# A change to a kernel

A Trainium2 kernel in raw Bass. Each change is traced through the code before it is run; then its result is given, and at the end why.

## The inputs

From the reference program:

~~~python
D_MODEL = 2048
BATCH = 1
SEQ = 256
DEPTH = 1
D_MIX = D_MODEL
SB_HEAD_DIM = 64
SB_WIDTH = D_MIX // 4
SB_HEADS = SB_WIDTH // SB_HEAD_DIM
SSM_WIDTH = D_MIX // 4
SSM_GROUP_CH = 16
SSM_GROUPS = SSM_WIDTH // SSM_GROUP_CH
SSM_STATE = 64
DIFF_WIDTH = D_MIX - SB_WIDTH - SSM_WIDTH
DIFF_HEAD_DIM = 64
DIFF_V_DIM = 2 * DIFF_HEAD_DIM
DIFF_HEADS = DIFF_WIDTH // DIFF_V_DIM
IN_COLS = 3 * SB_WIDTH + SSM_WIDTH + 3 * DIFF_WIDTH
N_GROUPS = 4
EXPERTS_PER_GROUP = 8
N_EXPERTS = N_GROUPS * EXPERTS_PER_GROUP
TOP_K_IN_GROUP = 2
D_EXPERT = D_MODEL // 4
Q_BLOCK = 128
EPS = 1e-6
kernel_name = 'hybrid_sb_s5_diffattn_hmoe'
~~~

The reference program's inputs, by name, type and shape:

~~~text
x: float32 [1, 256, 2048]
norm_mix_g: float32 [1, 2048]
w_in: float32 [1, 2048, 5120]
sb_norm_g: float32 [1, 512]
ssm_lam_re: float32 [1, 32, 64]
ssm_lam_im: float32 [1, 32, 64]
ssm_b_re: float32 [1, 32, 64, 16]
ssm_b_im: float32 [1, 32, 64, 16]
ssm_c_re: float32 [1, 32, 16, 64]
ssm_c_im: float32 [1, 32, 16, 64]
ssm_d: float32 [1, 32, 16]
ssm_log_dt: float32 [1, 32]
ssm_w_glu: float32 [1, 512, 512]
ssm_b_glu: float32 [1, 512]
ssm_norm_g: float32 [1, 512]
diff_lq1: float32 [1, 64]
diff_lk1: float32 [1, 64]
diff_lq2: float32 [1, 64]
diff_lk2: float32 [1, 64]
diff_subln_g: float32 [1, 128]
w_out: float32 [1, 2048, 2048]
norm_ffn_g: float32 [1, 2048]
router_group_w: float32 [1, 2048, 4]
router_group_b: float32 [1, 4]
router_expert_w: float32 [1, 4, 2048, 8]
router_expert_b: float32 [1, 4, 8]
expert_w1: float32 [1, 32, 2048, 512]
expert_w3: float32 [1, 32, 2048, 512]
expert_w2: float32 [1, 32, 512, 2048]
final_norm_g: float32 [2048]
~~~

## The kernel

This version passes the check below. Parts that the changes do not touch are left out, as marked.

~~~python
import concourse.bass as bass
from concourse import mybir
from contextlib import ExitStack
import math
D = 2048
T = 256
P = 128
TB = T // P
DC = D // P
SBW = D // 4
SBH = SBW // 64
SSW = D // 4
SG, SN, SC = SSW // 16, 64, 16
ST = SG * SN // P
# ... lines 15 to 21 left out
LAM_INIT = 0.8 - 0.6 * math.exp(-0.3 * 0)
QSCALE = 64 ** -0.5
NEG = -1e30
UW = 4096
SLOTS_A = 2
# ... lines 27 to 46 left out
UNITS_A = 2 * NB + len(OUT_UNITS)
ROWS = 8 * UNITS_A
BUFS = 4
def rows_done(part):
    return 2 * (part + 1)
DF_ROWS = (0, 5, 10, 15, 20)
# ... lines 53 to 63 stand in the diff
P_DF = P_SBN + 2
P_DFN = P_DF + 14
def build(nc, x, norm_mix_g, w_in, sb_norm_g, lam_re, lam_im, b_re, b_im, c_re, c_im, ssm_d, log_dt,
# ... lines 67 to 76 left out
    with ctx:
        def sb(name, shape, dt=F):
            return ctx.enter_context(nc.sbuf_tensor(name, shape, dt))
        def sem(name):
            return ctx.enter_context(nc.semaphore(name))
        ring4_at = -(-nc.sbuf_base // 32) * 32
        ring4 = sb("ring4", [P, 4 * UW])
        reg_e = sb("reg_e", [P, 2 * UW])
        reg_x = sb("reg_x", [P, TB * D])
        reg_t_at = -(-nc.sbuf_base // 32) * 32
        reg_t = sb("reg_t", [P, DC * T])
        reg_y_at = -(-nc.sbuf_base // 32) * 32
        reg_y = sb("reg_y", [P, DC * T])
        R = mybir.dt.float32r
        act_hi = nc.alloc_sbuf_tensor_at("act_hi", [P, DC, T], R, offset=reg_t_at)
        act_x = ring4[:, 2 * UW:3 * UW].rearrange("p (c t) -> p c t", t=T)
        act_lo = nc.alloc_sbuf_tensor_at("act_lo", [P, DC, T], R, offset=ring4_at + 4 * 2 * UW)
        w_hi = nc.alloc_sbuf_tensor_at("w_hi", [P, BUFS, 512], R, offset=ring4_at + 4 * 3 * UW)
        w_lo = nc.alloc_sbuf_tensor_at("w_lo", [P, BUFS, 512], R, offset=ring4_at + 4 * (3 * UW + BUFS * 512))
# ... lines 96 to 98 left out
        reg_d = sb("reg_d", [P, 8192])
# ... lines 100 to 112 left out
        def unit(s):
            return slot(s).rearrange("p (c n) -> p c n", n=512)
# ... lines 115 to 118 left out
        xt = v3(reg_x[:, :], D)
# ... lines 120 to 125 left out
        ph = reg_e[:, :].rearrange("p (k j t) -> p k j t", k=2, t=T)
# ... lines 127 to 155 left out
        ident = sb("ident", [P, P])
# ... lines 157 to 168 left out
        prow = sb("prow", [DC, 4, P])
# ... lines 170 to 173 left out
        spar = reg_s[0:ST, 1024:1024 + 3 * P].rearrange("p (k n) -> p k n", n=P)
        sw = sb("sw", [P, 24, ST])
        scol = sw[:, 19:24, :]
        dt2 = sb("dt2", [ST, 2])
        ki = sb("ki", [P, ST], I32)
        crT = sb("crT", [P, 2, ST, 32])
# ... lines 180 to 183 left out
        rw = sb("rw", [P, DC, 4 + NE])
        rbias = sb("rbias", [P, 4 + NE])
        g_rows = sb("g_rows", [P, DC])
# ... lines 187 to 192 left out
        pj, at = psb[0:4], psb[4:8]
        df_p0 = [at[r][:, 0:P] for r in range(2)]
        df_p1 = [at[r][:, P:3 * P] for r in range(2)]
        def out_bank(o, b):
            return (pj[b], pj[2 + b], at[2 + b], pj[b])[o]
# ... lines 198 to 203 stand in the diff
        slot_free = sem("slot_free")
        x_in = [sem(f"x_in{i}") for i in range(2)]
        lam_in = sem("lam_in")
# ... lines 207 to 218 left out
        vchain = sem("vchain")
# ... lines 220 to 228 left out
        x_hi = sem("x_hi")
        x_lo = sem("x_lo")
        tr_done = sem("tr_done")
        tr_evac = sem("tr_evac")
        pT_done = sem("pT_done")
# ... lines 234 to 239 stand in the diff
        cT_done = sem("cT_done")
        c_ready = sem("c_ready")
        pj_evac = sem("pj_evac")
# ... lines 243 to 358 left out
        h_sq_t = reg_s[:, 0:2048].rearrange("p (k b n) -> p k b n", k=2, b=TB)
        def h_columns(b, k):
            return xt[:, b, 512 * k:512 * k + 512].rearrange("p (q c) -> p c q", c=DC)
# ... lines 362 to 366 left out
        def combined(extra, b, c):
            return (extra + (ITERS - 1)) * 8 + FIN_ORDER.index((b, c)) + 2
        w_in_u = w_in.rearrange("l (c p) n -> p (l c) n", p=P)
        w_out_u = w_out.rearrange("l (c p) n -> p (l c) n", p=P)
        x_v = x.rearrange("o (b p) d -> p (o b) d", p=P)
        out_v = out.rearrange("o (b p) d -> p (o b) d", p=P)
        w1_v = e_w1.rearrange("l e (p h c) n -> p (l e) h c n", h=2, p=P)
        w3_v = e_w3.rearrange("l e (p h c) n -> p (l e) h c n", h=2, p=P)
# ... lines 375 to 385 stand in the diff
                sp.dma_start(prow[4 * i:4 * i + 4, 2, :], r.rearrange("l (c p) -> (l c) p", p=P)).then_inc(par_in, 16)
            sp.dma_start(prow[12:16, 2, :], ssm_d.rearrange("l (q g) c -> (l q) (g c)", q=4)).then_inc(par_in, 16)
            sp.dma_start(prow[0:1, 3, :], subln_g).then_inc(par_in, 16)
            def later_parameters():
                for k, (cn, c) in enumerate(((cnat, c_re), (cnat2, c_im))):
                    cv = c.rearrange("l (q g) c n -> (l g c) q n", q=4)
                    for d in range(2):
                        sp.dma_start(cn[:, :, d, :], cv).then_inc(c_in, 16)
                for i, r in enumerate((lq1, lk1, lq2, lk2)):
                    sp.dma_start(lamv[:, i, :], r.broadcast_to([P, 64])).then_inc(lq_in, 16)
                for k in range(NG):
                    sp.dma_start(rw[:, :, NG + EPG * k:NG + EPG * (k + 1)],
                                 re_w[:, k].rearrange("l (c p) e -> p (l c) e", p=P)).then_inc(rw_in, 16)
                sp.dma_start(rw[:, :, 0:NG], rg_w.rearrange("l (c p) e -> p (l c) e", p=P)).then_inc(rw_in, 16)
                sp.dma_start(g_rows[:, :], norm_ffn_g.rearrange("l (p c) -> p (l c)", p=P)).then_inc(gr_in, 16)
                sp.dma_start(rbias[:, 0:NG], rg_b.broadcast_to([P, NG])).then_inc(rw_in, 16)
                sp.dma_start(rbias[:, NG:], re_b.rearrange("l g e -> l (g e)").broadcast_to([P, NE])).then_inc(rw_in, 16)
            for n in range(UNITS_A):
                s = n % SLOTS_A
                if n < 2 * NB:
                    c0 = BLOCKS[n // 2][2]
                    src = w_in_u[:, 8 * (n % 2):8 * (n % 2) + 8, c0:c0 + 512]
                else:
# ... lines 409 to 418 stand in the diff
                    sp.dma_start(dst[:, 4:8, :], src[:, 4:8, :]).then_inc(ring_in[s], 16)
                else:
                    sp.dma_start(dst, src).then_inc(ring_in[s], 16)
                if n == 1:
                    later_parameters()
                if n == 12:
                    sp.wait_ge(sy_used, ST)
                    for b in range(TB):
                        sp.dma_start(xt[:, b, :], x_v[:, b, :]).then_inc(x2_in, 16)
            def item(n_, e):
                for k in range(6):
                    s = slot_of(k)
                    sp.wait_ge(slot_free, n_ * 6 + k + 1)
                    w = (w1_v, w3_v, w2_v)[k // 2]
                    src = w[:, ds(e, 1), k % 2, :, :]
                    sp.dma_start(unit(s) if k < 4 else unit2(s), src.rearrange("p e c n -> p (e c) n")).then_inc(ring_in[s], 16)
            item(0, 0)
            sp.wait_ge(rk_ready, 1)
            with sp.Fori(1, NE) as e:
                item(sp.value_load(c_int[0:1, ds(e, 1)], min_val=1, max_val=ITEMS - 1), e)
            sp.wait_ge(slot_free, (sp.value_load(n_extra[0:1, 0:1], min_val=1, max_val=EXTRA - 1) + NE) * 6 + 1)
            sp.dma_start(fg, final_g.unsqueeze(0).broadcast_to([P, D])).then_inc(fg_in, 16)
            parts = [(1, 0, 2), (1, 2, 4), (0, 0, 2), (0, 2, 3), (0, 3, 4)]
            for b, c0, c1 in parts:
                sp.wait_ge(f_out, 4 * (1 - b) + c1)
                w = slice(512 * c0, 512 * c1)
                sp.dma_start(out_v[:, b, w], xt[:, b, w]).then_inc(f_st, 16)
            sp.wait_ge(f_st, 16 * len(parts))
        @block.gpsimd
        def _(g):
            n = [0]
            def link(ins):
                n[0] += 1
                ins.then_inc(gchain, 1)
                g.wait_ge(gchain, n[0])
            G = nc.gpsimd
            link(G.memset(ident[:], 0.0))
            pick_ident = G.affine_select(out=ident[:, :], in_=ident[:, :], compare_op=ALU.not_equal, fill=1.0, base=0,
                                         pattern=[[-1, P]], channel_multiplier=1)
            pick_ident.then_inc(cst, 1)
            for t, val in ((ones, 1.0), (tri_neg, -1.0), (ones_neg, -1.0), (ident_b, 0.0), (ones_b, 1.0),
                           (before_b, 1.0), (mask_b, 0.0), (smask_b, 0.0), (stack2, 0.0), (cmask, 1.0)):
                last = G.memset(t[:], val)
            link(last)
            def pick(t, pattern, base, cm, op, fill):
                return G.affine_select(out=t, in_=t, compare_op=op, fill=fill, base=base, pattern=pattern,
# ... lines 465 to 474 left out
            link(G.iota(iota_i, [[1, SLOT]], base=0, channel_multiplier=0))
            G.tensor_copy(iota_s[:, :], iota_i).then_inc(cst, 1)
            G.memset(bnat[:, :, :, :], 0.0).then_inc(b_zero, 1)
            g.wait_ge(b_zero, 1)
            g.wait_ge(w0_in, 16)
            for k, b in enumerate((b_re, b_im)):
                bv = b.rearrange("l (j h) n c -> (l h) n j c", h=2)
                for h in range(2):
# ... lines 483 to 506 stand in the diff
            def item_landed(e):
                for k in range(6):
                    s = slot_of(k)
                    base = 16 * (UNITS_A // SLOTS_A) if s < SLOTS_A else 0
# ... lines 511 to 517 left out
        def _(a):
            A = nc.scalar
            cp = ACT.Copy
# ... lines 521 to 523 left out
            a.wait_ge(x_in[0], 16)
            A.activation(x_sqr[:, 0, :], xt[:, 0, :], ACT.Square, accum_out=rmsc[:, 0:1]).then_inc(xsum, 1)
            a.wait_ge(x_in[1], 16)
            A.activation(x_sqr[:, 1, 0:half], xt[:, 1, 0:half], ACT.Square, accum_out=rmsc[:, 14:15]).then_inc(xsum, 1)
# ... lines 528 to 530 left out
            A.activation(pcol[:, 0:49], at[2][:, 0:49], cp).then_inc(pT_evac, 1)
            a.wait_ge(rms_mm, 1)
            A.activation(rms_b, at[3][:, T:2 * T], cp).then_inc(rms_row, 1)
            row = [R0]
            def highs(done):
                while row[0] < min(done + BUFS, ROWS):
                    i = row[0]
                    u, c = i // 8, i % 8
                    if c == 0:
                        a.wait_ge(ring_in[u % SLOTS_A], 16 * (u // SLOTS_A + 1))
                    if i - R0 >= BUFS:
                        a.wait_ge(row_used, i - BUFS + 1)
                    A.activation(w_hi[:, i % BUFS, :], unit(u % SLOTS_A)[:, c, :], cp).then_inc(row_hi, 1)
                    row[0] += 1
            def evac(n_):
                kind, i, _c = BLOCKS[n_]
                highs(16 * (n_ + 1))
                a.wait_ge(row_used, 16 * (n_ + 1))
                for k in range(2):
                    src = pj[2 * (n_ % 2) + k]
                    if kind == "u":
                        last = A.activation(uT[:, 2 * k:2 * k + 2, :], v3(src[:, :], T), cp)
                    elif kind in ("sbq", "dfq"):
                        q = sq if kind == "sbq" else dq
                        last = A.activation(q[:, 4 * i + 2 * k:4 * i + 2 * k + 2, :], v3(src[:, :], T), cp, scale=QSCALE)
                    elif kind in ("sbk", "dfk"):
                        kt = sk if kind == "sbk" else dk
                        last = A.activation(kt[:, 4 * i + 2 * k:4 * i + 2 * k + 2, :], v3(src[:, :], T), cp)
                    elif kind == "sbv":
                        last = A.activation(sv[:, k, :], src[:, :], cp)
                    else:
                        last = A.activation(dv[:, k, 512 * i:512 * i + 512], src[:, :], cp)
                last.then_inc(pj_evac, 1)
            evac(0)
            a.wait_ge(tr_done, DC // 2)
            a.wait_ge(xsum, 3)
            a.wait_ge(bT_done, 8)
            for i in range(2):
                A.activation(bT[:, :, i:4:2, :], at[2 + i][:, :].rearrange("p (k q n) -> p k q n", k=2, n=P), cp).then_inc(bT_evac, 1)
            def decay(p):
                if p == 0:
                    a.wait_ge(s_decay, 1)
                    a.wait_ge(c_ready, 1)
                if p >= 2:
                    a.wait_ge(s_scan, p - 1)
                for i in range(2):
                    j = 2 * p + i
                    last = A.activation(s_rr[p % 2][:, i, 1:T], ones[:, 0:1].broadcast_to([P, T - 1]), cp, scale=scol[:, 0, j:j + 1])
# ... lines 579 to 594 stand in the diff
            a.dma_start(glu_w[:, :, :], w_glu.rearrange("l (c p) n -> p (l c) n", p=P)).then_inc(glu_in, 16)
            for q in range(4):
# ... lines 597 to 599 left out
            highs(rows_done(P_GLU))
# ... lines 601 to 604 left out
            highs(rows_done(P_GLU + 2))
            a.wait_ge(glu_y, 1)
            A.activation(nrm_sq[:, :, :], yT[:, 4:8, :], ACT.Square).then_inc(nsq, 1)
            highs(rows_done(P_SB))
            a.wait_ge(nsum, 1)
            A.activation(rstd_t, at[2][:, 0:T], ACT.Sqrt, scale=1.0 / SSW, bias=lam_s[:, 6:7]).then_inc(nrt, 1)
            for hp in range(SBH // 2):
                p = P_SB + 3 * hp
                highs(rows_done(p))
                a.wait_ge(z_done, hp + 1)
                for k in range(2):
                    A.activation(sp_a[:, k, :], at[k][:, 0:384], ACT.Abs).then_inc(z_abs, 1)
                a.wait_ge(z_abs, 6 * hp + 2)
                if hp == 0:
                    a.wait_ge(nrt, 1)
                A.activation(sp_e[:, :, :], sp_a[:, :, :], ACT.Exp, scale=-1.0).then_inc(z_abs, 2)
                a.wait_ge(z_abs, 6 * hp + 4)
                A.activation(sp_a[:, :, :], sp_e[:, :, :], ACT.Ln, bias=1.0).then_inc(z_abs, 2)
                highs(rows_done(p + 2))
                a.wait_ge(z_cum, hp + 1)
                if hp:
                    a.wait_ge(sbo_done, hp)
                for k in range(2):
                    last = A.activation(sb_w[:, k, :], at[k][:, 0:384], ACT.Exp)
                last.then_inc(z_w, 1)
# ... lines 630 to 636 stand in the diff
            a.wait_ge(sbo_evac, SBH // 2)
            A.activation(nrm_sq[:, :, :], yT[:, 0:4, :], ACT.Square).then_inc(nsq, 1)
            highs(rows_done(P_SBN))
            a.wait_ge(nsum, 2)
            A.activation(rstd_t, at[3][:, 0:T], ACT.Sqrt, scale=1.0 / SBW, bias=lam_s[:, 6:7]).then_inc(nrt, 1)
# ... lines 642 to 650 left out
            def df_copy(h):
                a.wait_ge(d_pv, h + 1)
                A.activation(yT[:, 8 + h, :], at[3][:, (h % 2) * T:(h % 2) * T + T], cp).then_inc(d_y, 1)
# ... lines 654 to 656 left out
            def df_roots(k):
                a.wait_ge(nsum, 3 + k)
                a.wait_ge(ny, 2 + k)
                for i in range(2):
                    last = A.activation(df_rt[:, 512 * i:512 * i + 512], at[i][:, :], ACT.Sqrt, scale=1.0 / P, bias=lam_s[:, 6:7])
                last.then_inc(nrt, 1)
            def y_high(k):
                a.wait_ge(row_used, 16 * (NB - 1) + 4 * k + 4)
                a.wait_ge(ny, (2, 1, 3, 4)[k])
                A.activation(act_hi[:, 4 * k:4 * k + 4, :], yT[:, 4 * k:4 * k + 4, :], cp).then_inc(y_hi, 1)
            for h in range(4):
                highs(rows_done(P_DF + 3 * h))
# ... lines 669 to 675 stand in the diff
            highs(rows_done(P_DFN))
            df_roots(0)
            y_high(0)
            highs(16 * NB - 8)
            y_high(1)
            highs(16 * NB - 4)
            y_high(2)
            evac(9)
            for h in range(4, DFH):
                highs(rows_out(0) + DF_ROWS[h - 4])
                df_exp(h)
                highs(rows_out(0) + DF_ROWS[h - 3])
                df_copy(h)
            df_squares(1)
            highs(rows_out(0) + DF_SUMS)
            df_roots(1)
            highs(rows_out(0) + DF_SUMS + 6)
            y_high(3)
            def h_squares(k):
                a.wait_ge(h_add, TB * (k + 1))
# ... lines 696 to 698 left out
                for b in range(TB):
                    last = A.activation(h_sq_t[:, k % 2, b, :], xt[:, b, w], ACT.Square, accum_out=fin[:, 4 * b + k:4 * b + k + 1])
                last.then_inc(h_sq, 1)
            def h_high(k):
                for b in range(TB):
                    A.activation(h_hi[:, b, :, 32 * k:32 * k + 32], h_columns(b, k), cp).then_inc(hp_hi, 1)
            def h_evac(n_):
                a.wait_ge(tr_done, DC // 2 + n_ + 1)
                for k in range(2):
                    c = 2 * n_ + k
                    last = A.activation(h_T[:, c, :], pj[2 + n_ % 2][:, k * T:(k + 1) * T], cp, scale=g_ffn[:, c:c + 1])
# ... lines 710 to 730 left out
            A.activation(ident_r[:, :], ident[:, :], cp).then_inc(id_r, 1)
# ... lines 732 to 739 left out
            def a_up(g_, n_, q):
# ... lines 741 to 743 left out
                A.activation(v3(a1, P), psb[0][:, :].rearrange("p (q f) -> p f q", f=EC), cp,
                             scale=g_slot[:, q, 0:1]).then_inc(e_a1, 1)
            def a_down(i_, n_, q):
                a.wait_ge(e_dn, n_ + 1)
                a.wait_ge(e_comb, i_ * 8 + 1)
                for k in range(4):
                    if k == 2:
                        a.wait_ge(slot_free, used(n_, 6))
                    A.activation(y_hi_t[64 * q:64 * q + 64, 512 * k:512 * k + 512],
                                 psb[3 + k // 2][64 * (k % 2):64 * (k % 2) + 64, :], cp).then_inc(e_yhi, 1)
# ... lines 754 to 776 left out
            for c in range(4):
                A.activation(psb[FIN_BANK[1, c]][:, :], xt[:, 1, 512 * c:512 * c + 512], cp).then_inc(f_resa, 1)
# ... lines 779 to 788 left out
        def _(v):
            V = nc.vector
            n = [0]
            def link(ins):
                n[0] += 1
                ins.then_inc(vchain, 1)
                v.wait_ge(vchain, n[0])
            MAGIC = 1.5 * 2.0 ** 23
            def exp_rows(dst, src, k, f, t, kint):
                link(V.tensor_scalar(dst, src, -87.0, 88.0, ALU.max, ALU.min))
                src = dst
                link(V.tensor_scalar(t, src, 1.0 / math.log(2.0), MAGIC, ALU.mult, ALU.add))
                link(V.tensor_scalar(k, t, MAGIC, -126.0, ALU.subtract, ALU.max))
                link(V.tensor_scalar(k, k, 127.0, None, ALU.min))
                link(V.scalar_tensor_tensor(f, k, -0.693359375, src, ALU.mult, ALU.add))
                link(V.scalar_tensor_tensor(f, k, 2.12194440054690583e-4, f, ALU.mult, ALU.add))
                link(V.tensor_scalar(t, f, 1.0 / 5040, None, ALU.mult))
                for c in (1.0 / 720, 1.0 / 120, 1.0 / 24, 1.0 / 6, 0.5, 1.0):
                    link(V.scalar_tensor_tensor(t, t, c, f, ALU.add, ALU.mult))
# ... lines 808 to 813 stand in the diff
                                   accum_out=rmsc[:, 15:16]).then_inc(xsum, 1)
            v.wait_ge(xsum, 3)
# ... lines 816 to 819 left out
            v.wait_ge(rstd_s, 2)
            v.wait_ge(cst, 1)
# ... lines 822 to 870 stand in the diff
            link(V.tensor_scalar(R(9), R(9), 1.0, None, ALU.add))
            link(V.tensor_tensor(R(10), R(8), R(8), ALU.mult))
# ... lines 873 to 880 left out
            link(V.tensor_scalar(R(10), R(10), 1.0, None, ALU.subtract))
# ... lines 882 to 887 left out
            link(V.tensor_tensor(R(16), R(16), R(17), ALU.subtract))
# ... lines 889 to 893 left out
            def c_gains():
                v.wait_ge(cT_done, 2)
                fre = scol[:, 3, :].unsqueeze(2).broadcast_to([P, ST, 32])
                fim = scol[:, 4, :].unsqueeze(2).broadcast_to([P, ST, 32])
                cr = at[0][:, :].rearrange("p (j c) -> p j c", c=32)
                ci = at[1][:, :].rearrange("p (j c) -> p j c", c=32)
                tc1 = reg_d[:, 0:512].rearrange("p (j c) -> p j c", c=32)
                tc2 = reg_d[:, 512:1024].rearrange("p (j c) -> p j c", c=32)
                for o, (f0, f1, op, sg) in enumerate(((fre, fim, ALU.subtract, 1.0), (fim, fre, ALU.add, -1.0))):
# ... lines 903 to 909 left out
                    v.wait_ge(c_ready, o + 1)
            v.wait_ge(k_zero, 1)
# ... lines 912 to 974 stand in the diff
                                       ALU.mult, ALU.add).then_inc(sy_evac, 1)
            for p in range(ST // 2):
# ... lines 977 to 997 left out
            for hp in range(SBH // 2):
                v.wait_ge(z_abs, 6 * hp + 6)
                if hp:
                    v.wait_ge(z_cum, hp)
# ... lines 1002 to 1006 left out
            link(V.tensor_tensor(lam_s[:, 4:5], lam_s[:, 2:3], lam_s[:, 3:4], ALU.subtract))
# ... lines 1008 to 1024 left out
            def df_diff(h):
# ... lines 1026 to 1034 left out
                V.scalar_tensor_tensor(df_a[:, P:3 * P], df_p1[0], ri[:, 2:3], df_t[:, P:3 * P],
                                       ALU.mult, ALU.subtract).then_inc(d_a, 1)
# ... lines 1037 to 1040 left out
            def y_low(k):
                v.wait_ge(y_hi, k + 1)
                w = slice(4 * k, 4 * k + 4)
                V.tensor_tensor(act_lo[:, w, :], yT[:, w, :], act_hi[:, w, :], ALU.subtract).then_inc(y_lo, 1)
# ... lines 1045 to 1063 left out
            def h_low(k):
                v.wait_ge(hp_hi, TB * (k + 1))
                for b in range(TB):
                    V.tensor_tensor(h_lo[:, b, :, 32 * k:32 * k + 32], h_columns(b, k), h_hi[:, b, :, 32 * k:32 * k + 32],
                                    ALU.subtract).then_inc(hp_lo, 1)
            v.wait_ge(x2_in, 16 * TB)
            for k in range(4):
                v.wait_ge(row_used, rows_out((5, 5, 6, 8)[k]))
                for b in range(TB):
                    w = slice(512 * k, 512 * k + 512)
                    V.tensor_tensor(xt[:, b, w], out_bank(k, b)[:, :], xt[:, b, w], ALU.add).then_inc(h_add, 1)
                if k:
                    h_low(k - 1)
            v.wait_ge(tr_done, DC)
# ... lines 1078 to 1145 left out
            def step(ins, g_, k):
                ins.then_inc(sel_step, 1)
# ... lines 1148 to 1166 left out
            def first_items():
                V.tensor_copy(c_int, x_c)
                V.tensor_scalar(n_extra, x_e[:, NE - 1:NE], float(NE), 1.0, ALU.subtract, ALU.max).then_inc(rk_ready, 1)
# ... lines 1170 to 1199 left out
            def v_gather(g_, nq, banks=BANKS, ms=range(DC // 2)):
                w = nq * SLOT
                for m in ms:
                    v.wait_ge(e_gath, g_ * 8 + m + 1)
                    V.tensor_tensor(xeT[m // 4][:, 2 * (m % 4):2 * (m % 4) + 2, 0:w],
                                    v3(psb[banks[m % 3]][:, :], QG * SLOT)[:, :, 0:w],
                                    g_rows[:, 2 * m:2 * m + 2].unsqueeze(2).broadcast_to([P, 2, w]), ALU.mult).then_inc(e_gev, 1)
# ... lines 1207 to 1218 left out
            def v_down(n_, q):
                for k in range(4):
                    v.wait_ge(e_yhi, n_ * 4 + k + 1)
                    w = slice(512 * k, 512 * k + 512)
                    V.tensor_tensor(y_lo_t[64 * q:64 * q + 64, w], psb[3 + k // 2][64 * (k % 2):64 * (k % 2) + 64, :],
                                    y_hi_t[64 * q:64 * q + 64, w], ALU.subtract).then_inc(e_ylo, 1)
            def v_add(i_, ks):
                for k in ks:
# ... lines 1227 to 1229 left out
                    V.tensor_tensor(xt[:, b, w], psb[6 + k % 2][:, :], xt[:, b, w], ALU.add).then_inc(e_acc, 1)
# ... lines 1231 to 1290 left out
            def v_residual(c):
                V.tensor_copy(psb[FIN_BANK[0, c]][:, :], xt[:, 0, 512 * c:512 * c + 512]).then_inc(f_resv, 1)
# ... lines 1293 to 1295 left out
            for k in range(4):
                v.wait_ge(e_yhi, n_last * 4 + k + 1)
                w = slice(512 * k, 512 * k + 512)
                V.tensor_tensor(y_lo_t[64:128, w], psb[3 + k // 2][64 * (k % 2):64 * (k % 2) + 64, :], y_hi_t[64:128, w],
                                ALU.subtract).then_inc(e_ylo, 1)
# ... lines 1301 to 1311 left out
            def f_scale(b):
                for c in range(4):
                    w = slice(512 * c, 512 * c + 512)
                    V.scalar_tensor_tensor(xt[:, b, w], psb[FIN_BANK[b, c]][:, :], rmsc[:, 6 + b:7 + b], fg[:, w],
# ... lines 1316 to 1322 left out
        def _(pe):
            M = nc.tensor.matmul
            TR = nc.tensor.transpose
            pe.wait_ge(cst, 1)
            def x_transposes(m, b):
                for k2 in range(2):
# ... lines 1329 to 1334 stand in the diff
            pe.wait_ge(x_in[1], 16)
# ... lines 1336 to 1355 stand in the diff
            x_transposes(7, 0)
            x_transposes(7, 1).then_inc(tr_done, 1)
            def b_transpose(n_):
# ... lines 1359 to 1361 left out
                TR(at[2 + n_ % 2][:, P * (n_ // 2):P * (n_ // 2) + P], bnat[:, k, 4 * q:4 * q + 4, :].rearrange("p a c -> p (a c)"), ident[:, :]).then_inc(bT_done, 1)
            def c_transpose(k):
                if k == 0:
                    pe.wait_ge(c_in, 16 * 4)
                    pe.wait_ge(tr_evac_v, DC)
                    pe.wait_ge(sp_read, 1)
                for q in range(4):
                    last = TR(at[k][:, P * q:P * q + P], (cnat, cnat2)[k][:, q, :, :].rearrange("p d n -> p (d n)"), ident[:, :])
                last.then_inc(cT_done, 1)
            row = [R0]
            def products(out, lhs, rhs, first, last_):
                for i, (p, q) in enumerate(((0, 0), (0, 1), (1, 0))):
                    last = M(out, lhs[p], rhs[q], start=first and i == 0, stop=last_ and i == 2, skip_group_check=True)
                return last
# ... lines 1376 to 1382 stand in the diff
                if u == 0 and cc == 0:
                    pe.wait_ge(w0_in, 16)
                if cc % 8 == (0 if u else 4):
                    pe.wait_ge(ring_in[u % SLOTS_A], 16 * (u // SLOTS_A + 1))
                if n_ == 0:
                    pe.wait_ge(tr_evac_v, max(cc + 1, 4))
                w = unit(u % SLOTS_A)[:, cc % 8, :]
                if BLOCKS[n_][0] == "sbv":
                    for b in range(TB):
                        last = M(banks[b][:, :], act_x[:, cc, b * P:(b + 1) * P], w, start=cc == 0, stop=cc == DC - 1,
                                 skip_group_check=True)
                else:
                    for ct in range(4):
                        last = M(banks[ct // 2][:, (ct % 2) * T:(ct % 2) * T + T], w[:, ct * P:(ct + 1) * P], act_x[:, cc, :],
                                 start=cc == 0 and ct % 2 == 0, stop=cc == DC - 1, skip_group_check=True)
                return last
            def project(part):
# ... lines 1400 to 1405 left out
                for cc in (2 * (part % 8), 2 * (part % 8) + 1):
                    if 16 * n_ + cc < R0:
                        native_row(n_, cc, banks).then_inc(row_used, 1)
                        continue
                    w = next_row()
                    if 16 * n_ + cc < R0 + DC:
                        pe.wait_ge(x_lo, X_ORDER.index(cc) + 1)
                    x_ = act_hi[:, cc, :], act_lo[:, cc, :]
                    if kind in ("sbv", "dfv"):
                        for b in range(TB):
                            last = products(banks[b][:, :], [t[:, b * P:(b + 1) * P] for t in x_], w, cc == 0, cc == DC - 1)
# ... lines 1417 to 1420 left out
                    last.then_inc(row_used, 1)
            def s_in(pair):
# ... lines 1423 to 1428 left out
                for k in range(2):
                    for j in (2 * pair, 2 * pair + 1):
                        rows = slice(32 * (j % 4), 32 * (j % 4) + 32)
                        ins = M(at[j % 2][:, k * T:(k + 1) * T], bT[rows, k, j // 4, :], uT[rows, j // 4, :], start=True, stop=True)
                        if k:
                            ins.then_inc(bu_done, 1)
            def s_y(pair):
# ... lines 1436 to 1439 left out
                for k in range(2):
                    for j in (2 * pair, 2 * pair + 1):
                        i = j % 4
                        ins = M(at[2 + q % 2][32 * i:32 * i + 32, 0:T], crT[:, k, j, :], s_s[pair % 2][:, k, j % 2, :],
                                start=k == 0, stop=k == 1)
                        if k:
                            ins.then_inc(sy_used, 1)
# ... lines 1447 to 1459 left out
            def sb_scores(hp):
# ... lines 1461 to 1463 left out
                else:
                    pe.wait_ge(z_w, hp)
# ... lines 1466 to 1474 left out
            def sb_cum(hp):
                pe.wait_ge(z_sp, hp + 1)
# ... lines 1477 to 1482 left out
            def sb_out(hp):
                pe.wait_ge(z_w, hp + 1)
                if hp:
                    pe.wait_ge(sbo_evac, hp)
# ... lines 1487 to 1561 left out
            def out_rows(n_, which=range(8)):
                for i in which:
# ... lines 1564 to 1573 left out
                    last.then_inc(row_used, 1)
# ... lines 1575 to 1589 left out
            def h_transpose(k):
                pe.wait_ge(h_add, TB * (k + 1))
# ... lines 1592 to 1619 left out
            pe.wait_ge(row_used, ROWS)
# ... lines 1621 to 1755 left out
            pe.wait_ge(hp_lo, 4 * TB)
# ... lines 1757 to 1828 left out
~~~

## The check

Each version is built for the chip and then run in the instruction-level simulator with its race detector on. The run must end, and the outputs must be finite and agree with the reference within bounds. A version can fail by a data race, a semaphore race, a deadlock, NaN or inf, wrong values, a read of memory that it has not written, or a refusal by the build. The simulator fills memory that was never written with NaN and refuses most reads of bytes that still belong to an earlier tile.

## Change 1, to the kernel above

~~~diff
--- before.py
+++ after.py
@@ -53,11 +53,12 @@
 DF_SUMS = 22
 def rows_out(n):
     return 8 * (2 * NB + n)
-R0 = 72
+R0 = 52
+R1 = 80
 X_ORDER = [(R0 + i) % DC for i in range(DC)]
 P_BT = 4
-S_STEP = [9] + [15 + 27 * k // 10 for k in range(ST // 2 - 1)]
-Y_STEP = [17 + (27 * k + 9) // 10 for k in range(ST // 2)]
+S_STEP = [9, 11, 14, 16, 19, 22, 25, 29]
+Y_STEP = [13, 15, 18, 21, 24, 27, 33, 40]
 P_GLU = Y_STEP[-1] + 3
 P_SB = P_GLU + 4
 P_SBN = P_SB + 3 * (SBH // 2) + 2
@@ -198,6 +199,9 @@
         ring_in = [sem(f"ring_in{i}") for i in range(SLOTS_B)]
         row_hi = sem("row_hi")
         row_lo = sem("row_lo")
+        row_lo_v = sem("row_lo_v")
+        tab_half = sem("tab_half")
+        tab_prod = sem("tab_prod")
         row_used = sem("row_used")
         y_hi = sem("y_hi")
         y_lo = sem("y_lo")
@@ -234,6 +238,7 @@
         pT_evac = sem("pT_evac")
         sp_done = sem("sp_done")
         sp_read = sem("sp_read")
+        sp_angle = sem("sp_angle")
         sT_done = sem("sT_done")
         bT_done = sem("bT_done")
         bT_evac = sem("bT_evac")
@@ -375,11 +380,11 @@
         w2_v = e_w2.rearrange("l e (p h c) n -> p (l e) h c n", h=2, p=P)
         @block.sync
         def _(sp):
-            for b in range(TB):
-                sp.dma_start(xt[:, b, :], x_v[:, b, :]).then_inc(x_in[b], 16)
             sp.dma_start(spar[:, 0, :], lam_re.rearrange("l (j h) n -> (l j) (h n)", h=2)).then_inc(lam_in, 16)
             sp.dma_start(spar[:, 1, :], lam_im.rearrange("l (j h) n -> (l j) (h n)", h=2)).then_inc(lam_in, 16)
             sp.dma_start(dt2[:, :], log_dt.rearrange("l (j h) -> (l j) h", h=2)).then_inc(lam_in, 16)
+            for b in range(TB):
+                sp.dma_start(xt[:, b, :], x_v[:, b, :]).then_inc(x_in[b], 16)
             sp.dma_start(prow[:, 0, :], norm_mix_g.rearrange("l (c p) -> (l c) p", p=P)).then_inc(par_in, 16)
             sp.dma_start(prow[:, 1, :], norm_ffn_g.rearrange("l (c p) -> (l c) p", p=P)).then_inc(par_in, 16)
             for i, r in enumerate((sb_norm_g, ssm_norm_g, b_glu)):
@@ -409,10 +414,13 @@
                     (c0, o), (c1, o1) = OUT_UNITS[n - 2 * NB][0], OUT_UNITS[n - 2 * NB][-1]
                     src = w_out_u[:, c0:c1 + 1, 512 * o:512 * o1 + 512]
                 if n >= SLOTS_A:
-                    if 8 * (n - SLOTS_A + 1) <= R0:
-                        sp.wait_ge(row_used, 8 * (n - SLOTS_A + 1))
-                    else:
-                        sp.wait_ge(row_lo, 8 * (n - SLOTS_A + 1) - R0)
+                    past = 8 * (n - SLOTS_A + 1)
+                    if past < R0 + 8:
+                        sp.wait_ge(row_used, min(past, R0))
+                    if R0 < past <= R1:
+                        sp.wait_ge(row_lo_v, past - R0)
+                    if past > R1:
+                        sp.wait_ge(row_lo, past - R1)
                 dst = slot(s).rearrange("p (c n) -> p c n", n=src.shape[-1])
                 if n == 0:
                     sp.dma_start(dst[:, 0:4, :], src[:, 0:4, :]).then_inc(w0_in, 16)
@@ -483,24 +491,11 @@
                     g.dma_start(bnat[64 * h:64 * h + 64, k, :, 16 * h:16 * h + 16], bv[h]).then_inc(b_in, 16)
             G.memset(ph[:, 0, :, 0:1], 1.0)
             G.memset(ph[:, 1, :, 0:1], 0.0).then_inc(k_zero, 1)
-            row = [R0]
-            def lows(done):
-                while row[0] < min(done + BUFS, ROWS):
-                    i = row[0]
-                    u, c = i // 8, i % 8
-                    g.wait_ge(row_hi, i - R0 + 1)
-                    G.tensor_tensor(w_lo[:, i % BUFS, :], unit(u % SLOTS_A)[:, c, :], w_hi[:, i % BUFS, :], ALU.subtract).then_inc(row_lo, 1)
-                    row[0] += 1
-                g.wait_ge(row_lo, row[0] - R0)
-            def x_low(chunks):
-                for c in chunks:
-                    g.wait_ge(row_used, R0 - DC + X_ORDER.index(c) + 1)
-                    G.tensor_tensor(act_lo[:, c, :], act_x[:, c, :], act_hi[:, c, :], ALU.subtract).then_inc(x_lo, 1)
-            g.wait_ge(x_hi, 1)
-            x_low(X_ORDER[0:12])
-            lows(R0)
-            x_low(X_ORDER[12:])
-            lows(ROWS)
+            for i in range(R1, ROWS):
+                g.wait_ge(row_hi, i - R0 + 1)
+                G.tensor_tensor(w_lo[:, i % BUFS, :], unit(i // 8 % SLOTS_A)[:, i % 8, :], w_hi[:, i % BUFS, :],
+                                ALU.subtract).then_inc(row_lo, 1)
+            g.wait_ge(row_lo, ROWS - R1)
             g.wait_ge(hp_hi, 4 * TB)
             for b in range(TB):
                 G.tensor_tensor(h_lo[:, b, :, 96:128], h_columns(b, 3), h_hi[:, b, :, 96:128], ALU.subtract).then_inc(hp_lo, 1)
@@ -579,16 +574,23 @@
                 last.then_inc(s_decay, 1)
             decay(0)
             decay(1)
+            def half_products(j):
+                A.activation(ph[:, 0, j, 128:256], ph[:, 1, j, 0:128], cp, scale=sw[:, 3, j:j + 1])
+                return A.activation(ph[:, 1, j, 128:256], ph[:, 0, j, 0:128], cp, scale=sw[:, 3, j:j + 1])
+            a.wait_ge(tab_half, 1)
+            for p in range(ST // 2):
+                half_products(2 * p)
+                half_products(2 * p + 1).then_inc(tab_prod, 1)
             evac(1)
             a.wait_ge(tr_evac_v, DC)
             for k in range(4):
                 last = A.activation(act_hi[:, 4 * k:4 * k + 4, :], act_x[:, 4 * k:4 * k + 4, :], cp)
             last.then_inc(x_hi, 1)
-            for p in range(2, 5):
+            for p in range(2, 7):
                 decay(p)
             evac(2)
-            for p in range(5, ST // 2):
-                decay(p)
+            highs(60)
+            decay(7)
             evac(3)
             highs(rows_done(Y_STEP[-1]))
             a.wait_ge(s_state, ST // 2)
@@ -630,7 +632,7 @@
                 highs(rows_done(p + 3))
                 a.wait_ge(sbo_done, hp + 1)
                 A.activation(yT[:, hp, :], at[2][:, 0:T], cp).then_inc(sbo_evac, 1)
-                if hp == 1:
+                if hp == 0:
                     evac(5)
             evac(6)
             a.wait_ge(ny, 1)
@@ -669,7 +671,7 @@
                 df_exp(h)
                 highs(rows_done(P_DF + 3 * h + 3))
                 df_copy(h)
-                if h == 2:
+                if h == 1:
                     evac(7)
             df_squares(0)
             evac(8)
@@ -808,6 +810,16 @@
                 link(V.tensor_scalar(kint, k, 127.0, 2.0 ** 23, ALU.add, ALU.mult))
                 link(V.scalar_tensor_tensor(dst, t, 1.0, kint.bitcast(F), ALU.add, ALU.mult))
             V.memset(lam_s[:, 6:7], EPS).then_inc(eps_set, 1)
+            v.wait_ge(lam_in, 16 * 3)
+            V.tensor_copy(spar[:, 2, :].rearrange("p (h n) -> p h n", h=2),
+                          dt2[:, :].unsqueeze(2).broadcast_to([ST, 2, 64])).then_inc(sp_done, 1)
+            v.wait_ge(sT_done, 1)
+            V.tensor_copy(sw[:, 0:3, :], at[2][:, 64:64 + 3 * ST].rearrange("p (k j) -> p k j", j=ST)).then_inc(sp_read, 1)
+            v.wait_ge(sp_read, 1)
+            R = lambda i: sw[:, i, :]
+            exp_rows(R(16), R(2), R(5), R(6), R(7), ki[:, :])
+            link(V.tensor_tensor(R(2), R(0), R(16), ALU.mult))
+            V.tensor_tensor(R(3), R(1), R(16), ALU.mult).then_inc(sp_angle, 1)
             v.wait_ge(x_in[1], 16)
             half = D // 2
             V.scalar_tensor_tensor(x_sqr[:, 1, half:], xt[:, 1, half:], 1.0, xt[:, 1, half:], ALU.mult, ALU.mult,
@@ -822,49 +834,56 @@
             for b in range(TB):
                 last = V.tensor_scalar(rms_d[:, b, :], ident[:, :], rmsc[:, 6 + b:7 + b], None, ALU.mult)
             last.then_inc(rms_diag, 1)
-            v.wait_ge(lam_in, 16 * 3)
-            V.tensor_copy(spar[:, 2, :].rearrange("p (h n) -> p h n", h=2),
-                          dt2[:, :].unsqueeze(2).broadcast_to([ST, 2, 64])).then_inc(sp_done, 1)
-            v.wait_ge(sT_done, 1)
-            V.tensor_copy(sw[:, 0:3, :], at[2][:, 64:64 + 3 * ST].rearrange("p (k j) -> p k j", j=ST)).then_inc(sp_read, 1)
             v.wait_ge(pT_evac, 1)
             v.wait_ge(rms_row, 1)
-            for c in range(DC):
+            def x_evac(c):
                 v.wait_ge(tr_done, c // 2 + 1)
                 V.scalar_tensor_tensor(act_x[:, c, :], psb[c // 2][:, (c % 2) * T:(c % 2) * T + T], g_mix[:, c:c + 1], rms_b,
                                        ALU.mult, ALU.mult).then_inc(tr_evac_v, 1)
-            v.wait_ge(sp_read, 1)
-            R = lambda i: sw[:, i, :]
-            exp_rows(R(16), R(2), R(5), R(6), R(7), ki[:, :])
-            link(V.tensor_tensor(R(2), R(0), R(16), ALU.mult))
-            link(V.tensor_tensor(R(3), R(1), R(16), ALU.mult))
+            def between(ins, c):
+                n[0] += 1
+                ins.then_inc(vchain, 1)
+                x_evac(c)
+                v.wait_ge(vchain, n[0])
+            for c in range(4):
+                x_evac(c)
             c1 = 6.28125
             c2 = 1.935307179586e-3 - (1.935307179586e-3 % 2.0 ** -20)
             c3 = 2 * math.pi - c1 - c2
+            v.wait_ge(sp_angle, 1)
             V.tensor_scalar(R(4), R(2), -87.0, 88.0, ALU.max, ALU.min)
-            link(V.tensor_scalar(R(5), R(3), 1.0 / (2 * math.pi), MAGIC, ALU.mult, ALU.add))
+            between(V.tensor_scalar(R(5), R(3), 1.0 / (2 * math.pi), MAGIC, ALU.mult, ALU.add), 4)
             V.tensor_scalar(R(14), R(4), 1.0 / math.log(2.0), MAGIC, ALU.mult, ALU.add)
-            link(V.tensor_scalar(R(5), R(5), MAGIC, None, ALU.subtract))
+            between(V.tensor_scalar(R(5), R(5), MAGIC, None, ALU.subtract), 5)
             V.tensor_scalar(R(12), R(14), MAGIC, -126.0, ALU.subtract, ALU.max)
-            link(V.scalar_tensor_tensor(R(6), R(5), -c1, R(3), ALU.mult, ALU.add))
+            between(V.scalar_tensor_tensor(R(6), R(5), -c1, R(3), ALU.mult, ALU.add), 6)
             V.tensor_scalar(R(12), R(12), 127.0, None, ALU.min)
-            link(V.scalar_tensor_tensor(R(6), R(5), -c2, R(6), ALU.mult, ALU.add))
+            between(V.scalar_tensor_tensor(R(6), R(5), -c2, R(6), ALU.mult, ALU.add), 7)
             V.scalar_tensor_tensor(R(13), R(12), -0.693359375, R(4), ALU.mult, ALU.add)
             V.tensor_scalar(ki[:, :], R(12), 127.0, 2.0 ** 23, ALU.add, ALU.mult)
-            link(V.scalar_tensor_tensor(R(6), R(5), -c3, R(6), ALU.mult, ALU.add))
+            between(V.scalar_tensor_tensor(R(6), R(5), -c3, R(6), ALU.mult, ALU.add), 8)
             V.scalar_tensor_tensor(R(13), R(12), 2.12194440054690583e-4, R(13), ALU.mult, ALU.add)
-            link(V.tensor_scalar(R(6), R(6), 0.5, None, ALU.mult))
+            between(V.tensor_scalar(R(6), R(6), 0.5, None, ALU.mult), 9)
             V.tensor_scalar(R(14), R(13), 1.0 / 5040, None, ALU.mult)
-            link(V.tensor_tensor(R(7), R(6), R(6), ALU.mult))
+            between(V.tensor_tensor(R(7), R(6), R(6), ALU.mult), 10)
             def exp_step(c):
                 V.scalar_tensor_tensor(R(14), R(14), c, R(13), ALU.add, ALU.mult)
+            def sine_step(k):
+                V.scalar_tensor_tensor(R(8), R(8), (-1) ** ((k - 1) // 2) / math.factorial(k), R(7), ALU.add, ALU.mult)
+                return V.scalar_tensor_tensor(R(9), R(9), (-1) ** ((k + 1) // 2) / math.factorial(k + 1), R(7), ALU.add, ALU.mult)
             exp_step(1.0 / 720)
             V.tensor_scalar(R(8), R(7), 1.0 / math.factorial(13), None, ALU.mult)
-            link(V.tensor_scalar(R(9), R(7), -1.0 / math.factorial(14), None, ALU.mult))
-            for k, c in zip((11, 9, 7, 5, 3), (1.0 / 120, 1.0 / 24, 1.0 / 6, 0.5, 1.0)):
-                exp_step(c)
-                V.scalar_tensor_tensor(R(8), R(8), (-1) ** ((k - 1) // 2) / math.factorial(k), R(7), ALU.add, ALU.mult)
-                link(V.scalar_tensor_tensor(R(9), R(9), (-1) ** ((k + 1) // 2) / math.factorial(k + 1), R(7), ALU.add, ALU.mult))
+            between(V.tensor_scalar(R(9), R(7), -1.0 / math.factorial(14), None, ALU.mult), 11)
+            exp_step(1.0 / 120)
+            between(sine_step(11), 12)
+            exp_step(1.0 / 24)
+            between(sine_step(9), 13)
+            exp_step(1.0 / 6)
+            between(sine_step(7), 14)
+            exp_step(0.5)
+            between(sine_step(5), 15)
+            exp_step(1.0)
+            link(sine_step(3))
             V.scalar_tensor_tensor(R(4), R(14), 1.0, ki[:, :].bitcast(F), ALU.add, ALU.mult)
             V.scalar_tensor_tensor(R(8), R(8), 1.0, R(6), ALU.add, ALU.mult)
             link(V.scalar_tensor_tensor(R(9), R(9), -0.5, R(7), ALU.add, ALU.mult))
@@ -912,63 +931,98 @@
             link(V.tensor_copy(sw[:, 0:2, :], scol[:, 1:3, :]))
             w_ = 1
             now, nxt = (R(0), R(1)), (R(2), R(3))
-            while w_ < T:
+            while w_ < T // 2:
                 if w_ == 64:
                     c_gains()
                 pr, pi = (t.unsqueeze(2).broadcast_to([P, ST, w_]) for t in now)
                 er, ei = ph[:, 0, :, 0:w_], ph[:, 1, :, 0:w_]
-                if w_ < 128:
-                    t1, t2, t3, t4 = (reg_d[:, 1024 * i:1024 * i + 1024].rearrange("p (j t) -> p j t", j=ST)[:, :, 0:w_] for i in range(4))
-                    V.tensor_tensor(R(5), now[0], now[0], ALU.mult)
-                    V.tensor_tensor(R(6), now[1], now[1], ALU.mult)
-                    V.scalar_tensor_tensor(nxt[1], now[0], 2.0, now[1], ALU.mult, ALU.mult)
-                    V.tensor_tensor(t1, er, pr, ALU.mult)
-                    V.tensor_tensor(t2, ei, pi, ALU.mult)
-                    V.tensor_tensor(t3, er, pi, ALU.mult)
-                    link(V.tensor_tensor(t4, ei, pr, ALU.mult))
-                    V.tensor_tensor(nxt[0], R(5), R(6), ALU.subtract)
-                    V.tensor_tensor(ph[:, 0, :, w_:2 * w_], t1, t2, ALU.subtract)
-                    link(V.tensor_tensor(ph[:, 1, :, w_:2 * w_], t3, t4, ALU.add))
+                t1, t2, t3, t4 = (reg_d[:, 1024 * i:1024 * i + 1024].rearrange("p (j t) -> p j t", j=ST)[:, :, 0:w_] for i in range(4))
+                V.tensor_tensor(R(5), now[0], now[0], ALU.mult)
+                V.tensor_tensor(R(6), now[1], now[1], ALU.mult)
+                V.scalar_tensor_tensor(nxt[1], now[0], 2.0, now[1], ALU.mult, ALU.mult)
+                V.tensor_tensor(t1, er, pr, ALU.mult)
+                V.tensor_tensor(t2, ei, pi, ALU.mult)
+                V.tensor_tensor(t3, er, pi, ALU.mult)
+                link(V.tensor_tensor(t4, ei, pr, ALU.mult))
+                V.tensor_tensor(nxt[0], R(5), R(6), ALU.subtract)
+                V.tensor_tensor(ph[:, 0, :, w_:2 * w_], t1, t2, ALU.subtract)
+                last = V.tensor_tensor(ph[:, 1, :, w_:2 * w_], t3, t4, ALU.add)
+                if w_ == T // 4:
+                    last.then_inc(tab_half, 1)
+                    v.wait_ge(tab_half, 1)
                 else:
-                    t1 = reg_d[:, 0:2048].rearrange("p (j t) -> p j t", j=ST)
-                    t2 = reg_d[:, 2048:4096].rearrange("p (j t) -> p j t", j=ST)
-                    V.tensor_tensor(t1, er, pr, ALU.mult)
-                    link(V.tensor_tensor(t2, ei, pi, ALU.mult))
-                    link(V.tensor_tensor(ph[:, 0, :, w_:2 * w_], t1, t2, ALU.subtract))
-                    V.tensor_tensor(t1, er, pi, ALU.mult)
-                    link(V.tensor_tensor(t2, ei, pr, ALU.mult))
-                    link(V.tensor_tensor(ph[:, 1, :, w_:2 * w_], t1, t2, ALU.add))
+                    link(last)
                 w_ *= 2
                 now, nxt = nxt, now
+            def second_half(p):
+                v.wait_ge(tab_prod, p + 1)
+                for j in (2 * p, 2 * p + 1):
+                    V.scalar_tensor_tensor(ph[:, 0, j, 128:256], ph[:, 0, j, 0:128], sw[:, 2, j:j + 1], ph[:, 0, j, 128:256],
+                                           ALU.mult, ALU.subtract)
+                    last = V.scalar_tensor_tensor(ph[:, 1, j, 128:256], ph[:, 1, j, 0:128], sw[:, 2, j:j + 1],
+                                                  ph[:, 1, j, 128:256], ALU.mult, ALU.add)
+                link(last)
+            def x_lows(q):
+                c = X_ORDER[2 * q]
+                v.wait_ge(x_hi, 1)
+                v.wait_ge(row_used, R0 - DC + 2 * q + 2)
+                V.tensor_tensor(act_lo[:, c:c + 2, :], act_x[:, c:c + 2, :], act_hi[:, c:c + 2, :], ALU.subtract).then_inc(x_lo, 2)
+            def v_lows(a_, b_):
+                for i in range(a_, b_):
+                    v.wait_ge(row_hi, i - R0 + 1)
+                    V.tensor_tensor(w_lo[:, i % BUFS, :], unit(i // 8 % SLOTS_A)[:, i % 8, :], w_hi[:, i % BUFS, :],
+                                    ALU.subtract).then_inc(row_lo_v, 1)
+            def low_parts(p, at_):
+                if p == 3 and at_ >= 4:
+                    x_lows(at_ - 4)
+                if p == 4 and at_ % 2 == 1:
+                    x_lows(2 + at_ // 2)
+                if p == 5 and at_ in (0, 2, 4):
+                    x_lows(5 + at_ // 2)
+                if p == 5 and at_ == 3:
+                    v_lows(R0, R0 + 2)
+                if p == 5 and at_ == 4:
+                    v_lows(R0 + 2, R0 + 4)
+                if p >= 6:
+                    i = R0 + 4 + 12 * (p - 6) + 2 * at_
+                    v_lows(i, i + 2)
             def s_pair(p):
                 v.wait_ge(bu_done, 2 * p + 2)
                 js = slice(2 * p, 2 * p + 2)
                 st = s_s[p % 2]
                 bu = ps45[:, :].rearrange("p (j r t) -> p j r t", j=2, t=T)
+                second_half(p)
                 for k in range(2):
                     last = V.tensor_tensor(s_ab[:, k, :, :, :].rearrange("p r j t -> p j r t"), bu,
                                            ph[:, k, js, :].unsqueeze(2).broadcast_to([P, 2, 2, T]), ALU.mult)
+                    if k == 0:
+                        low_parts(p, 0)
                 last.then_inc(s_prod, 1)
+                low_parts(p, 1)
                 v.wait_ge(s_prod, p + 1)
                 V.tensor_tensor(s_v[:, 0, :, :], s_ab[:, 0, 0, :, :], s_ab[:, 1, 1, :, :], ALU.subtract)
                 V.tensor_tensor(s_v[:, 1, :, :], s_ab[:, 0, 1, :, :], s_ab[:, 1, 0, :, :], ALU.add).then_inc(s_rot, 1)
+                low_parts(p, 2)
                 v.wait_ge(s_rot, p + 1)
                 v.wait_ge(s_decay, p + 2)
                 for r in range(2):
                     last = V.tensor_tensor_scan(s_w[:, r, :], s_rr[p % 2].rearrange("p j t -> p (j t)"),
                                                 s_v[:, r, :, :].rearrange("p j t -> p (j t)"), 0.0, ALU.mult, ALU.add)
                 last.then_inc(s_scan, 1)
+                low_parts(p, 3)
                 v.wait_ge(s_scan, p + 1)
                 for k in range(2):
                     ph_k = ph[:, k, js, :].rearrange("p j t -> p (j t)").unsqueeze(1).broadcast_to([P, 2, 2 * T])
                     last = V.tensor_tensor(s_df[:, k, :, :], s_w[:, :, :], ph_k, ALU.mult)
                 last.then_inc(s_out, 1)
+                low_parts(p, 4)
                 v.wait_ge(s_out, p + 1)
                 if p >= 2:
                     v.wait_ge(sy_used, 2 * p - 2)
                 flat = [st[:, r, :, :].rearrange("p j t -> p (j t)") for r in range(2)]
                 V.tensor_tensor(flat[0], s_df[:, 0, 0, :], s_df[:, 1, 1, :], ALU.add)
                 V.tensor_tensor(flat[1], s_df[:, 0, 1, :], s_df[:, 1, 0, :], ALU.subtract).then_inc(s_state, 1)
+                low_parts(p, 5)
             def s_skip(q):
                 v.wait_ge(sy_used, 4 * q + 4)
                 V.scalar_tensor_tensor(uT[:, q, :], uT[:, q, :], d_sk[:, q:q + 1], at[2 + q % 2][:, 0:T],
@@ -1329,6 +1383,10 @@
                     c = 2 * m + k2
                     last = TR(psb[m][:, k2 * T + b * P:k2 * T + b * P + P], xt[:, b, c * P:(c + 1) * P], ident[:, :])
                 return last
+            pe.wait_ge(sp_done, 1)
+            for i in range(3):
+                last = TR(at[2][:, 64 + 16 * i:80 + 16 * i], spar[:, i, :], ident[0:16, 0:16])
+            last.then_inc(sT_done, 1)
             pe.wait_ge(x_in[0], 16)
             for m in range(6):
                 x_transposes(m, 0)
@@ -1336,20 +1394,16 @@
             for m in range(3):
                 x_transposes(m, 1).then_inc(tr_done, 1)
             pe.wait_ge(par_in, 16 * 7)
+            pe.wait_ge(sp_read, 1)
             for i in range(3):
                 TR(at[2][:, 16 * i:16 * i + 16], prow[:, i, :], ident[0:16, 0:16])
             TR(at[2][:, 48:49], prow[0:1, 3, :], ident[0:1, 0:1]).then_inc(pT_done, 1)
             pe.wait_ge(cst, 2)
             pe.wait_ge(rms_diag, 1)
             M(at[3][:, T:2 * T], ones[:, :], rms_d.rearrange("p b t -> p (b t)"), start=True, stop=True).then_inc(rms_mm, 1)
-            pe.wait_ge(sp_done, 1)
-            pe.wait_ge(pT_evac, 1)
-            for i in range(3):
-                last = TR(at[2][:, 64 + 16 * i:80 + 16 * i], spar[:, i, :], ident[0:16, 0:16])
-            last.then_inc(sT_done, 1)
             for m in range(3, 6):
                 x_transposes(m, 1).then_inc(tr_done, 1)
-            pe.wait_ge(sp_read, 1)
+            pe.wait_ge(pT_evac, 1)
             x_transposes(6, 0)
             x_transposes(6, 1).then_inc(tr_done, 1)
             pe.wait_ge(rms_row, 1)
@@ -1376,7 +1430,10 @@
             def next_row():
                 i = row[0]
                 row[0] += 1
-                pe.wait_ge(row_lo, i - R0 + 1)
+                if i < R1:
+                    pe.wait_ge(row_lo_v, i - R0 + 1)
+                else:
+                    pe.wait_ge(row_lo, i - R1 + 1)
                 return w_hi[:, i % BUFS, :], w_lo[:, i % BUFS, :]
             def native_row(n_, cc, banks):
                 u = 2 * n_ + cc // 8
~~~

### Trace

**Step 1, hunks in order.**
- Constants: `R0` 72→52, new `R1 = 80`; new `S_STEP`, `Y_STEP`. P_GLU becomes 43, P_SB 47, P_SBN 61, P_DF 63, P_DFN 77.
- New semaphores `row_lo_v`, `tab_half`, `tab_prod`, `sp_angle`.
- SP: parameter loads precede the x loads; slot reuse waits are rewritten over `row_used`, `row_lo_v`, `row_lo`.
- Pool: x lows removed; weight lows only for rows 80 and up.
- ACT: `half_products` into `ph[..., 128:256]`; decays regrouped; `highs(60)`; evac(5), evac(7) earlier.
- V: S5 parameters first; `x_evac` interleaved; doubling loop stops at 128; `second_half`, `x_lows`, `v_lows` inside `s_pair`.
- PE: spar transposes into at[2] go first; `next_row` picks a semaphore by row.

**Step 2, SP.** For n=2..7, `past` = 8..48 waits `row_used` at that value. At n=8, past=56: `row_used` 52 and `row_lo_v` 4, covering rows 48..55. n=9: `row_lo_v` 12; n=11: 28. n=12: past=88, `row_lo` 8, rows 80..87. Each covers the old unit's last reader. Each of the three semaphores has one incrementing engine.

**Step 3, at[2] and at[3] in the prologue.** PE writes at[2] columns 64.. and raises `sT_done`. V reads them and raises `sp_read`, which PE awaits before `prow` goes to the same bank. ACT's read raises `pT_evac`, awaited before `x_transposes(6, 0)`. Between, PE touches psb[0..5] only. at[3] is held by `rms_row`. No collision of the kind the Trainium skill's PSUM page warns of.

**Step 4, V parameters.** `exp_rows` links each result. R(3) raises `sp_angle`, awaited before R(5). `between` is called with c = 4..15, each once, so `tr_evac_v` reaches 16. The polynomial order 11, 9, 7, 5, 3 keeps its partners 1/120, 1/24, 1/6, 0.5, 1. Values unchanged.

**Step 5, table.** w_ = 1, 2, ..., 64 is seven trips. On the seventh `now` is (R0,R1) and `nxt` is (R2,R3), so z^128 sits in `sw[:, 2]`, `sw[:, 3]`. ACT puts ei·zi and er·zi in the upper half; V forms er·zr − that and ei·zr + that: correct. `tab_half` orders ACT after V, and `tab_prod >= p+1` orders V after ACT. The in-place operand is exact elementwise with two tensor inputs. `link(last)` closes the read that follows.

**Step 6, x lows.** X_ORDER = 4..15, 0..3. q=0 writes chunks 4,5 after `row_used` 38; their last native rows are 36,37. q=5: chunks 14,15 after 48. q=7: chunks 2,3 after 52, rows 50,51. `act_lo` overlays `act_x`; ACT's read is covered by `x_hi`. PE awaits `x_lo` 1..16. These closings hold.

**Step 7, deadlock over V, ACT, PE.** p=5: x_lows need `row_used` 48, 50, 52 (parts 23..25), with s_y(4) at part 24 needing `s_state` 5. At p=6, rows 56..63 need `row_used` up to 60; rows 58,59 are given at part-position 1 and s_in(7) needs `s_prod` 7, raised before it. Row 64 high needs evac(3) after decay(7), which awaits `s_scan` 6: met. At p=7 the rows run 68..79, ending exactly at R1. s_y(7) at part 40 follows `s_state` 8. The exact places of s_skip and of the PE driver are left out; the printed counts leave no cycle.

**Step 8, moved evacuations.** evac(5) needs rows up to 95, part 47, and comes after part 50; block 7 starts at part 56. evac(7) needs part 63 and block 9 starts at part 72, so h==1 (by part 69) is in time.

**Step 9, w_hi and w_lo reuse.** Row i≥56 high awaits `row_used >= i-3`; the low follows `row_hi`, so w_lo[i%4] is free. At i=80 Pool awaits `row_hi` 29, whose ACT write awaited `row_used` 77. Closed for buffers of this ring.

**Step 10, who orders the DMA before the high read?** `highs` does `if c == 0: a.wait_ge(ring_in[u % SLOTS_A], 16 * (u // SLOTS_A + 1))`. With R0=72 the first row had u=9, c=0, so the wait was met. With R0=52 the first row has u=6, c=52%8=4. No wait on `ring_in[0] >= 64` is issued. Nor does `if i - R0 >= BUFS` apply for rows 52..55. So the four activations read `unit(0)[:, 4..7, :]` with no wait of their own.

Could an earlier wait on ACT order it? evac(0), evac(1), evac(2) call highs(16), highs(32), highs(48); the last bounds at min(52, ROWS), so no row is taken and no ring_in wait occurs. evac(2) awaits `row_used` 48, meaning rows 0..47, units 0..5. Unit 6 goes to slot 0 and SP issues it after `row_used` 40. PE waits for its landing only at row 48: `pe.wait_ge(ring_in[u % SLOTS_A], ...)` with cc%8==0; that row raises `row_used` to 49, above what ACT awaited.

Other routes: decay(6) awaits `s_scan` 5; V before that scan awaited at most `row_used` 42 (x_lows q=2). `x_hi`, `tab_half`, `c_ready` are earlier still. V's x_lows(6) awaits 50, so V's own reads are ordered, but nothing passes that back to ACT before row 52.

**Step 11, consequence.** ACT's reads of slot 0, chunks 4..7, and the DMA write of unit 6 are unordered. With favourable timing the data may have landed, giving right values; a detector that works by ordering reports the pair regardless. Later rows are ordered: row 56 has c=0 and waits for unit 7, and row 80 has c=0 also.

**Step 12, weighing.** Arithmetic, slot reuse and progress all closed on the printed lines. The single open pair is ACT reading unit 6 against its load. It is missing on every schedule, though wrong values would need late data. The forecast is a data race on slot 0 at ACT's row 52.

Verdict before the run: it fails with a data race (chance of passing: 14 in 100).

### Result

The version failed with a data race.

~~~text
RaceCondition: Single-core race (core 0)
READ(ring4) without proper synchronization with prior op WRITE(ring4) that updates ring_in0 to 64, but this READ only waited on ring_in0 >= 48. The prior op is SDMA packets on HWDGE queue of SP (qSPDynamicHW) engines 0,1,2,3,4,5,6,7,8,9,10,11,12,13,14,15 (#35 on engine 0).
Prior Instruction I-103 :  SP DMACopy wait:S[row_used]>=40 out=[dt.float32@ring4_set:[[16384, 128], [512, 8], [1, 512]]] in=[dt.float32@in_w_in_dram_set+1024:[[5120, 128], [655360, 8], [1, 512]]] queue=qSPDynamicHW mode=Copy oob_is_err=True cce_op=AluOpType.bypass single_packet=False ant_dge_precooked=True  update:S[ring_in0]+=16
Current Instruction I-731 : ACT Activation out=[dt.float32r@w_hi_51_set:[[2048, 128], [1, 512]]] in=[dt.float32@ring4_set+2048:[[16384, 128], [1, 512]], 0, 1, 0] func=ActivationFunctionType.Copy  update:S[row_hi]++1
~~~

## Trying a fix

Step 10 found it. I-731 is ACT's row 52 read, `ring4_set+2048` being chunk 4 of slot 0; I-103 is SP's load of unit 6, raising `ring_in0` to 64. `highs` must also await its unit at `i == R0`; later reads then follow through `row_hi`.

~~~diff
--- before.py
+++ after.py
@@ -532,5 +532,5 @@
                     i = row[0]
                     u, c = i // 8, i % 8
-                    if c == 0:
+                    if c == 0 or i == R0:
                         a.wait_ge(ring_in[u % SLOTS_A], 16 * (u // SLOTS_A + 1))
                     if i - R0 >= BUFS:
~~~

At row 52, `u` is 6, so ACT awaits `ring_in[0] >= 64` before reading chunks 4 to 7. V reads them only after `row_hi`. Unit 6 needs only `row_used` 40, so no cycle arises, and unit 8 is issued after `row_lo_v` 4, behind this wait. The remaining risk is a fault the race hid: left-out users of the bytes under `w_hi` and `w_lo`, now written earlier, or the left-out driver's order. The printed counts favour a pass. Chance of passing: 83 in 100.

The patched version passed the check.

The pass confirms that the wait on `ring_in[0]` cures the race, and the check finds no second fault in the left-out lines that the forecast named; a chip was not part of the run. No order beyond the needed one is added, since row 52 cannot be read before its load lands. Nothing of the change is given up.

## Why change 1 failed

The Trainium skill's DMA page gives the rule: only the full completion count means that all data has landed, so a reader needs an order after that count. Before the change `R0 = 72` began unit 9 at c = 0, where `if c == 0:` supplied it. A chip would be exposed too: ACT could split stale or half-landed weights. Whether the load is late in practice is not run.

The trace in hindsight. Step 10 decided it: u = 6, c = 4, ACT knowing only `row_used` 48, the load issued after 40. Its forecast of a data race at row 52 was right.

Step 3 is false in "Between, PE touches psb[0..5] only": before awaiting `pT_evac`, PE also issues `M(at[3][:, T:2 * T], ...)`, which is psb[7]. That is still a different bank from at[2], so its conclusion stands.

Step 7's "s_in(7) needs `s_prod` 7" rests on the left-out body of `s_in`, as its absence of a cycle rests on the left-out PE driver. The patched version's pass settles that doubt for the simulator.

Step 1 is too wide in "SP: parameter loads precede the x loads": only the three loads that raise `lam_in` move ahead of x, and the `prow` loads still follow it. No later step rests on this.

To carry over. When a change moves the start of a loop that waits for a load only at unit boundaries, compute the first index's offset inside its unit; if it is not zero, find a wait of that same engine that puts the read after the load of that unit, directly or through another engine's semaphore.
